# A change to a kernel

A Trainium2 kernel in raw Bass. Each change is traced through the code before it is run; then its result is given, and at the end why.

## The inputs

From the reference program:

~~~python
D_MODEL = 1024
BATCH = 1
SEQ = 256
DEPTH = 1
DEC_BATCH = 1
DEC_SEQ = 2048
PAST_LEN = 128
GRID_W = 64
EPS = 1e-6
N_HEADS = 8
N_KV_HEADS = 2
HEAD_DIM = 64
D_ATTN = N_HEADS * HEAD_DIM
D_KV = N_KV_HEADS * HEAD_DIM
Q_BLOCK = 128
ROPE_THETA = 10000.0
SSM_HEADS = 8
SSM_HEAD_DIM = 64
D_SSM = SSM_HEADS * SSM_HEAD_DIM
SSM_STATE = 64
SSM_GROUPS = 2
CONV_K = 5
CHUNK = 128
D_XBC = D_SSM + 2 * SSM_GROUPS * SSM_STATE
D_MIX = D_ATTN + D_SSM
D_IN_PROJ = D_ATTN + 2 * D_KV + D_SSM + D_XBC + 2 * SSM_HEADS
N_EGROUPS = 4
EXPERTS_PER_GROUP = 8
N_EXPERTS = N_EGROUPS * EXPERTS_PER_GROUP
TOP_K = 2
D_EXPERT = 512
MOE_BLOCK = 128
N_MOD = 6
kernel_name = "hymba_axial_gqa_bissd_hmoe_encoder"
~~~

The reference program's inputs, by name, type and shape:

~~~text
x_prompt: float32 [1, 256, 1024]
x_sample: float32 [1, 2048, 1024]
c_prompt: float32 [1, 1024]
c_sample: float32 [1, 1024]
w_ada: float32 [1, 1024, 6144]
b_ada: float32 [1, 6144]
norm1_g: float32 [1, 1024]
w_in: float32 [1, 1024, 2064]
q_norm_g: float32 [1, 64]
k_norm_g: float32 [1, 64]
attn_out_g: float32 [1, 512]
conv_w: float32 [1, 5, 1, 768]
conv_b: float32 [1, 768]
a_log: float32 [1, 2, 8]
dt_bias: float32 [1, 2, 8]
d_skip: float32 [1, 8]
ssm_norm_g: float32 [1, 512]
w_out: float32 [1, 1024, 1024]
norm2_g: float32 [1, 1024]
w_rg: float32 [1, 1024, 4]
b_rg: float32 [1, 4]
w_re: float32 [1, 4, 1024, 8]
b_re: float32 [1, 4, 8]
w1: float32 [1, 32, 1024, 512]
w3: float32 [1, 32, 1024, 512]
w2: float32 [1, 32, 512, 1024]
final_g: float32 [1024]
~~~

## The kernel

This version passes the check below. Parts that the changes do not touch are left out, as marked.

~~~python
import math
from contextlib import ExitStack
import numpy as np
import concourse.bass as bass
# ... lines 5 to 10 stand in the diff
P = 128
D = 1024
KC = D // P
S_PROMPT, S_SAMPLE = 256, 2048
T = S_PROMPT + S_SAMPLE
NT = T // P
NT0 = S_PROMPT // P
ST = 256
NST = T // ST
HD = 64
NH, NKV = 8, 2
# ... lines 22 to 24 left out
SSM_H, SSM_G, SSM_N = 8, 2, 64
D_SSM = 512
D_XBC = D_SSM + 2 * SSM_G * SSM_N
XC = D_XBC // P
# ... lines 29 to 32 left out
CONV_BASE = (4, 268)
CONV_W = CONV_BASE[1] + S_SAMPLE
NG, EG = 4, 8
NE = NG * EG
# ... lines 37 to 39 left out
def wait(eng, sem, value):
    if not (isinstance(value, int) and value <= 0):
        eng.wait_ge(sem, value)
def wait_alone(eng, sem, value, passed):
    if isinstance(value, int):
        wait(eng, sem, value)
    else:
        eng.wait_ge(sem, value)
        eng.sem_inc(passed, 1)
class Tally:
    def __init__(self, eng, sem):
        self.eng, self.sem, self.base, self.n = eng, sem, 0, 0
    def done(self, instruction):
        instruction.then_inc(self.sem, 1)
        self.n += 1
    def link(self, instruction):
        self.done(instruction)
        self.eng.wait_ge(self.sem, self.base + self.n)
    def here(self):
        return self.base + self.n
    def at(self, base):
        self.base, self.n = base, 0
def rows_of(vector, n, length, offset=0):
    return bass.AP(tensor=vector.tensor, offset=offset, ap=[[0, n], [1, length]])
def setup_phase(nc, I, S, R):
    ctx = ExitStack()
    with ctx:
        def sb(name, shape, dt=F32):
            return ctx.enter_context(nc.sbuf_tensor(name, shape, dt))
        def sem(name):
            return ctx.enter_context(nc.semaphore(name))
        NV = 16 + 8 + 8 + TAPS * XC + XC + 4 + 4
        rows = sb("small_rows", [NV, P])
# ... lines 73 to 84 left out
        zeroed, zero_out, dve_s = sem("zeroed"), S["pool_dma"]["zero_out"], sem("dve_setup")
        NJ = 6 * D // 512
        block = ctx.enter_context(nc.Block())
        @block.sync
        def _(sp):
            at = 0
            for src in ("c_prompt", "c_sample", "norm1_g", "norm2_g", "conv_w", "conv_b", "attn_out_g", "ssm_norm_g"):
# ... lines 92 to 96 left out
                sp.dma_start(rows[at:at + n, :], flat.rearrange("(r p) -> r p", p=P)).then_inc(rows_in, 16)
                at += n
            assert at == NV
            sp.dma_start(S["ident"][:, :], I["const_ident"]).then_inc(rows_in, 16)
# ... lines 101 to 109 left out
        @block.gpsimd
        def _(gp):
# ... lines 112 to 121 stand in the diff
        def _(pe):
            pe.wait_ge(rows_in, 16 * 10)
            nc.tensor.transpose(psum[:, 0, 0:NV], rows[:, :], S["ident"][0:NV, 0:NV]).then_inc(cols_ready, 1)
# ... lines 125 to 134 left out
            nc.tensor.transpose(psum[:, 3, 0:96], mrows[:, :], S["ident"][0:96, 0:96]).then_inc(mcols_ready, 1)
# ... lines 136 to 149 left out
            nc.vector.tensor_copy(S["cols"][:, :], psum[:, 0, 0:NV]).then_inc(cols_done, 1)
# ... lines 151 to 176 left out
def input_phase(nc, I, S, R):
    ctx = ExitStack()
    with ctx:
        def sb(name, shape, dt=F32):
            return ctx.enter_context(nc.sbuf_tensor(name, shape, dt))
        def sem(name):
# ... lines 183 to 189 stand in the diff
        qn = sb("qk_norm", [P, 2, NQK * HD])
        rot = sb("rotary_parts", [P, 4, NQK * HD // 2])
        qr = sb("qk_rotated", [P, 2, NQK * HD])
# ... lines 193 to 211 stand in the diff
        var_ready, rms_ready, qr_ready = sem("head_var_ready"), sem("head_rms_ready"), sem("qr_ready")
        q_turned, k_turned, q_staged, k_kept = sem("q_turned"), sem("k_turned"), sem("q_staged"), sem("k_kept")
        conv_ready, tail_ready = sem("conv_ready"), sem("tail_ready")
        act_own, dve_own = sem("act_own"), sem("dve_own")
        block = ctx.enter_context(nc.Block())
        conv_rows = R["conv"].rearrange("(c p) t -> p c t", p=P)
        SAMPLE_STEPS = range(1, NST)
        @block.sync
        def _(sp):
            def load_x(s, g):
                for j in range(2):
                    src = I["x_sample"][0, bass.ds((s - 1) * ST + j * P, P), :] if g else I["x_prompt"][0, j * P:(j + 1) * P, :]
                    wait_alone(sp, xhat_ready, s * 2 - 1 + j, S["passed"])
                    sp.dma_start(x[:, j, :], src).then_inc(x_in[j], 16)
            load_x(0, 0)
            sp.dma_start(rope[:, :, :, :], I["const_rope"]).then_inc(consts_in, 16)
            for h0, n, name in ((0, NH, "q_norm_g"), (NH, NKV, "k_norm_g")):
                src = bass.AP(tensor=I[name].tensor, offset=0, ap=[[0, P], [0, n], [1, HD]])
                sp.dma_start(gain[:, h0:h0 + n, :], src).then_inc(consts_in, 16)
            for s, p, g in steps(sp):
# ... lines 232 to 234 left out
                for j in range(2):
                    rows = bass.ds(s * ST + j * P, P)
# ... lines 237 to 255 stand in the diff
            gp.memset(raw[:, 0, :, 0:4], 0.0)
            gp.memset(raw[:, 1, :, 0:4], 0.0)
            gp.memset(tail[:, :, :], 0.0).then_inc(pool_zero, 1)
        @block.scalar
        def _(act):
            own = Tally(act, act_own)
# ... lines 262 to 271 stand in the diff
                wait(act, qr_ready, s * 2 + j - 1)
                act.activation(qk[:, j, 0:NH * HD], ps_o[:, 0, :], ACT.Copy).then_inc(q_taken, 1)
# ... lines 274 to 281 stand in the diff
                act.wait_ge(var_ready, s * 2 + j + 1)
                own.link(act.activation(hst[:, j, 1, :], hst[:, j, 0, :], ACT.Ln, scale=1.0 / HD, bias=S["eps"][:, :]))
                act.activation(hst[:, j, 2, :], hst[:, j, 1, :], ACT.Exp, scale=-0.5).then_inc(rms_ready, 1)
            def take_z(s, j):
                act.wait_ge(proj[2], s * 3 + j + 1)
                wait(act, z_out[j], s * 16)
                act.activation(zs[:, j, :], ps_o[:, 2, :], ACT.Copy).then_inc(z_staged, 1)
# ... lines 289 to 307 left out
        def _(pe):
# ... lines 309 to 313 left out
                    last = nc.tensor.transpose(ps_x[:, k, :], xhat[:, j, k * P:(k + 1) * P], S["ident"][:, :])
                last.then_inc(x_turned, 1)
            def project(p, j, r, parts):
                at = 0
# ... lines 318 to 334 left out
                    last = nc.tensor.transpose(ps_q[0:HD, h, :], qr[:, j, h * HD:(h + 1) * HD], S["ident"][:, :])
# ... lines 336 to 338 left out
                    last = nc.tensor.transpose(ps_k[0:HD, h, :], qr[:, j, (NH + h) * HD:(NH + h + 1) * HD], S["ident"][:, :])
# ... lines 340 to 362 left out
                pe.wait_ge(z_staged, s * 2 + 2)
                project_xbc(s, p, 2)
# ... lines 365 to 370 stand in the diff
                for k in range(KC):
                    last = nc.vector.tensor_scalar(n1T[:, p, k, j * P:(j + 1) * P], ps_x[:, k, :], S["nscale"][:, 0, g, k:k + 1],
                                                   S["nshift"][:, 0, g, k:k + 1], ALU.mult, ALU.add)
                last.then_inc(n1_ready, 1)
            def heads(s, g, j):
# ... lines 376 to 378 left out
                nc.vector.tensor_reduce(hst[:, j, 0, :], qn[:, j, :].rearrange("p (h d) -> p h d", h=NQK), AX.X,
                                        ALU.add).then_inc(var_ready, 1)
# ... lines 381 to 390 left out
                for part, half, fn in zip(parts, (0, 1, 1, 0), (0, 1, 0, 1)):
                    table = rope[:, bass.ds(t, 1), fn, :].rearrange("p o (a d) -> p o a d", a=2).to_broadcast([P, NQK, 2, HD // 4])
                    last = nc.vector.tensor_tensor(part, halves[:, :, :, half, :], table, ALU.mult)
                own.link(last)
                nc.vector.tensor_tensor(out[:, :, :, 0, :], parts[0], parts[1], ALU.subtract)
# ... lines 396 to 406 stand in the diff
                        wcol = S["cols"][:, 32 + tap * XC + c:33 + tap * XC + c]
                        if tap == 0:
                            bcol = S["cols"][:, 32 + TAPS * XC + c:33 + TAPS * XC + c]
# ... lines 410 to 415 left out
                last.then_inc(ready, 1)
# ... lines 417 to 420 left out
            affine(0, 0, 0, 1)
# ... lines 422 to 427 stand in the diff
                keep_qk(s, 1)
# ... lines 429 to 432 left out
                if g == 0 or last:
                    wait(dve, tail_ready, g)
# ... lines 435 to 442 stand in the diff
                assert own.n == (STEP if g and not last else FIRST), own.n
def query_tiles(eng, n):
# ... lines 445 to 452 left out
def attention_phase(nc, S, R, g):
# ... lines 454 to 587 stand in the diff
    GW = W // SSM_G
    HG = SSM_H // SSM_G
    ACS, EA, DT, DTDE, CD = range(5)
    with ctx:
        def sb(name, shape, dt=F32):
            return ctx.enter_context(nc.sbuf_tensor(name, shape, dt))
        def sem(name):
            return ctx.enter_context(nc.semaphore(name))
# ... lines 596 to 625 left out
        block = ctx.enter_context(nc.Block())
# ... lines 627 to 629 left out
        def _(sp):
            for name, dst, n in (("dt_bias", bias, N2), ("a_log", aneg, N2), ("d_skip", dskip, H)):
                sp.dma_start(dst[:, :], rows_of(I[name], P, n)).then_inc(smalls, 16)
            sp.dma_start(masks[:, :, :], I["const_masks"]).then_inc(smalls, 16)
            for a, b, col in spans:
                for c in range(XC):
                    dst = cT[:, a:b] if c == XC - 1 else xb[:, c, a:b]
                    sp.dma_start(dst, convv[:, c, col:col + b - a]).then_inc(loaded[0], 16)
# ... lines 638 to 653 left out
                nc.gpsimd.tensor_tensor(sacs[:, :, :], S["ident"][:, :].rearrange("p (o n) -> p o n", o=1).to_broadcast([P, N2, P]),
                                        stats[:, bass.ds(c, 1), ACS, :].rearrange("p o h -> p (o h)").rearrange("p (h o) -> p h o", o=1).to_broadcast([P, N2, P]),
                                        ALU.mult).then_inc(sacs_ready, 1)
# ... lines 657 to 730 left out
                    nc.tensor.transpose(b_x[:, n * P:(n + 1) * P], xs[:, p, n, :], S["ident"][:, :])
                wait(pe, cbm_ready, c)
                nc.tensor.transpose(b_c[:, 0:P], xs[:, p, 4, :], S["ident"][:, :])
# ... lines 734 to 870 left out
    ctx = ExitStack()
    H, W = SSM_H, D_SSM
# ... lines 873 to 875 left out
        def sb(name, shape, dt=F32):
            return ctx.enter_context(nc.sbuf_tensor(name, shape, dt))
        def sem(name):
            return ctx.enter_context(nc.semaphore(name))
# ... lines 880 to 889 left out
        yo_ready, yo_taken, carry_ready, g_ready, own_s, stored = (sem(n) for n in ("yo_ready", "yo_taken", "back_carry_ready", "gated_ready", "back_own", "gated_stored0"))
        stored = [stored, sem("gated_stored1")]
        block = ctx.enter_context(nc.Block())
        LAST = NT - 1
        @block.sync
        def _(sp):
            sp.dma_start(z[:, :, :], R["z"].rearrange("(c p) n -> p c n", p=P)).then_inc(z_in, 16)
            with sp.Fori(0, NT // 2) as i:
                for p in range(2):
                    wait_alone(sp, g_ready, i * 2 + p + 1, S["passed"])
                    sp.dma_start(R["mix"][bass.ds((i * -2 + (LAST - p)) * P, P), W:2 * W], ym[:, p, :]).then_inc(stored[p], 16)
            for p in range(2):
                sp.wait_ge(stored[p], 16 * NT // 2)
# ... lines 903 to 912 left out
        def _(act):
            act.wait_ge(z_in, 16)
            for k in range(2):
                half = slice(k * (NT // 2), (k + 1) * (NT // 2))
                act.activation(z[:, half, :], z[:, half, :], ACT.Silu).then_inc(z_ready, 1)
# ... lines 918 to 962 left out
    ctx = ExitStack()
    with ctx:
        def sb(name, shape, dt=F32):
            return ctx.enter_context(nc.sbuf_tensor(name, shape, dt))
        def sem(name):
            return ctx.enter_context(nc.semaphore(name))
# ... lines 969 to 982 left out
        junk = sb("squares_out", [P, D])
        st = sb("mix_stat", [P, 2, 3, 3])
        hs = sb("h_stat", [P, 2, 3])
        ps_m = ctx.enter_context(nc.psum_tensor("ps_mixT", [P, KC, P], F32))
        ps_n = ctx.enter_context(nc.psum_tensor("ps_n2T", [P, KC, P], F32))
        ps_o = ctx.enter_context(nc.psum_tensor("ps_out", [P, D], F32))
        ps_r = ctx.enter_context(nc.psum_tensor("ps_router", [P, 512], F32))
        consts_in = sem("consts_in_o")
        m_in, x_in, h_out, n2_out = ([sem(f"{n}{j}") for j in range(2)] for n in ("m_in", "res_in", "h_out", "n2_out"))
        rms_ready, mn_ready, m_turned, mT_ready, o_ready, o_taken = (sem(n) for n in ("mix_rms_ready", "mn_ready", "m_turned", "mT_ready", "o_ready", "o_taken_o"))
# ... lines 993 to 995 left out
        block = ctx.enter_context(nc.Block())
        SPANS = ((0, 512), (512, 768), (768, 1024))
        def is_last(t):
            return isinstance(t, int) and t == NT - 1
# ... lines 1000 to 1003 left out
            def load(t, p):
                wait_alone(sp, mn_ready, t - 1, S["passed"])
                sp.dma_start(m[:, p, :], R["mix"][bass.ds(t * P, P), :]).then_inc(m_in[p], 16)
                wait_alone(sp, h_ready, t - 1, S["passed"])
                src = I["x_sample"][0, bass.ds((t - NT0) * P, P), :] if group(t) else I["x_prompt"][0, t * P:(t + 1) * P, :]
                sp.dma_start(x[:, p, :], src).then_inc(x_in[p], 16)
# ... lines 1010 to 1065 left out
                    last = nc.tensor.transpose(ps_m[:, k, :], m[:, p, k * P:(k + 1) * P], S["ident"][:, :])
# ... lines 1067 to 1071 left out
                    last = nc.tensor.transpose(ps_n[:, k, :], n2[:, p, k * P:(k + 1) * P], S["ident"][:, :])
# ... lines 1073 to 1147 left out
    ctx = ExitStack()
# ... lines 1149 to 1151 left out
        def sb(name, shape, dt=F32):
            return ctx.enter_context(nc.sbuf_tensor(name, shape, dt))
        def sem(name):
            return ctx.enter_context(nc.semaphore(name))
# ... lines 1156 to 1175 left out
        block = ctx.enter_context(nc.Block())
        HT = NT // 2
        @block.sync
        def _(sp):
            sp.dma_start(rank_w[:, :], I["const_rank"]).then_inc(loaded, 16)
            sp.dma_start(ones[:, :], I["const_masks"][:, 2, :]).then_inc(loaded, 16)
            sp.dma_start(tables[:, :], rows_of(I["const_tables"], P, 12 + MB)).then_inc(loaded, 16)
# ... lines 1183 to 1195 left out
        def _(act):
            act.wait_ge(both, 1)
            act.activation(gk[:, 3], gk[:, 2], ACT.Exp).then_inc(act_s, 1)
            act.wait_ge(both, 2)
            act.activation(g1[:, 6, :], g1[:, 5, :], ACT.Exp).then_inc(act_s, 1)
# ... lines 1201 to 1284 left out
    ctx = ExitStack()
    MB = MAX_BLOCKS
    with ctx:
        def sb(name, shape, dt=F32):
            return ctx.enter_context(nc.sbuf_tensor(name, shape, dt))
        def sem(name):
            return ctx.enter_context(nc.semaphore(name))
# ... lines 1292 to 1309 left out
        block = ctx.enter_context(nc.Block())
# ... lines 1311 to 1315 left out
            def load(e, j):
                for dst, name in ((w1, "w1"), (w3, "w3"), (w2, "w2")):
                    src = I[name][0, bass.ds(e, 1), :, :].rearrange("o (k p) n -> p (o k) n", p=P)
                    n = D if name == "w2" else DE
                    sp.dma_start(dst[:, j, :].rearrange("p (k n) -> p k n", n=n), src).then_inc(w_in[j], 16)
# ... lines 1321 to 1361 left out
            def turn(b, j, i):
                pe.wait_ge(xg_in[j], i * 16 + 16)
                pe.wait_ge(xT_ready, b)
                for k in range(KC):
                    last = nc.tensor.transpose(ps_x[:, k, :], xg[:, j, k * P:(k + 1) * P], S["ident"][:, :])
                last.then_inc(turned, 1)
# ... lines 1368 to 1379 left out
                    last = nc.tensor.transpose(ps_h[:, c, :], hb[:, j, c * P:(c + 1) * P], S["ident"][:, :])
# ... lines 1381 to 1452 left out
def combine_phase(nc, I, S, R, O):
    ctx = ExitStack()
    with ctx:
        def sb(name, shape, dt=F32):
            return ctx.enter_context(nc.sbuf_tensor(name, shape, dt))
        def sem(name):
            return ctx.enter_context(nc.semaphore(name))
# ... lines 1460 to 1467 left out
        junk = sb("squares_end", [P, D])
        st = sb("end_stat", [P, 2, 3])
        consts_in = sem("consts_in_c")
        h_in, stored = ([sem(f"{n}{j}") for j in range(2)] for n in ("h_in_c", "stored_c"))
# ... lines 1472 to 1474 left out
        block = ctx.enter_context(nc.Block())
        def is_last(t):
            return isinstance(t, int) and t == NT - 1
# ... lines 1478 to 1480 left out
        def _(sp):
            def load(t, p):
                wait_alone(sp, res_ready, t - 1, S["passed"])
                sp.dma_start(h[:, p, :], R["h"][bass.ds(t * P, P), :]).then_inc(h_in[p], 16)
                wait_alone(sp, gated, t - 1, S["passed"])
                for k, dst in enumerate((ya, yb)):
                    sp.dma_start(dst[:, p, :], R["y"][bass.ds(t * P + k * T, P), :]).then_inc(y_in[p], 16)
# ... lines 1488 to 1491 left out
            for t, p in query_tiles(sp, NT):
# ... lines 1493 to 1495 left out
                dst = O["sample"][0, bass.ds((t - NT0) * P, P), :] if group(t) else O["prompt"][0, t * P:(t + 1) * P, :]
# ... lines 1497 to 1500 left out
        def _(gp):
            gp.wait_ge(consts_in, 48)
            for t, p in query_tiles(gp, NT):
                wait_alone(gp, summed, t + 1, S["passed"])
                wait_alone(gp, res_ready, t - 1, S["passed"])
                gp.tensor_tensor(yg[:, p, :], yb[:, p, :], gate[:, group(t), :], ALU.mult).then_inc(gated, 1)
        @block.scalar
        def _(act):
            own = Tally(act, act_own)
            def weigh(t, p):
                act.wait_ge(y_in[p], (t - p) * 16 + 32)
                act.wait_ge(ws_ready, t + 1)
                act.activation(ya[:, p, :], ya[:, p, :], ACT.Identity, scale=ws[:, p, 0:1]).then_inc(a_ready, 1)
# ... lines 1514 to 1523 left out
        def _(dve):
# ... lines 1525 to 1534 left out
            for t, p in query_tiles(dve, NT):
# ... lines 1536 to 1539 left out
                wait(dve, stored[p], (t - p) * 8)
                nc.vector.tensor_tensor(o[:, p, :], yg[:, p, :], h[:, p, :], ALU.add).then_inc(res_ready, 1)
# ... lines 1542 to 1545 left out
def clear_released(nc):
    numbers = sorted(nc.released_uncleared_semaphores)
    with nc.Block() as block:
        @block.gpsimd
        def _(gp):
            first = previous = numbers[0]
            for n in numbers[1:] + [None]:
                if n != previous + 1:
                    gp.sem_clear(range(first, previous + 1))
                    first = n
# ... lines 1556 to 1562 stand in the diff
    keep = ExitStack()
    with keep:
        def sb(name, shape, dt=F32, stack=keep):
            S[name] = stack.enter_context(nc.sbuf_tensor(name, shape, dt))
        S["passed"] = keep.enter_context(nc.semaphore("passed"))
        S["pool_dma"] = {n: keep.enter_context(nc.semaphore(n)) for n in (
            "zero_out", "scattered", "idx_in0", "idx_in1", "didx_in0", "didx_in1", "xg_in0", "xg_in1", "y_out0", "y_out1")}
        sb("ident", [P, P])
        sb("eps", [P, 1])
        sb("cols", [P, 16 + 8 + 8 + TAPS * XC + XC + 4 + 4])
        sb("nscale", [P, 2, 2, KC])
        sb("nshift", [P, 2, 2, KC])
        sb("dt_raw", [P, NT, 2 * SSM_H])
# ... lines 1576 to 1583 stand in the diff
                setup_phase(nc, I, S, R)
# ... lines 1585 to 1633 left out
~~~

## The check

Each version is built for the chip and then run in the instruction-level simulator with its race detector on. The run must end, and the outputs must be finite and agree with the reference within bounds. A version can fail by a data race, a semaphore race, a deadlock, NaN or inf, wrong values, a read of memory that it has not written, or a refusal by the build. The simulator fills memory that was never written with NaN and refuses most reads of bytes that still belong to an earlier tile.

## Change 1, to the kernel above

~~~diff
--- before.py
+++ after.py
@@ -5,6 +5,7 @@
 from concourse import mybir
 F32 = mybir.dt.float32
 I32 = mybir.dt.int32
+F32R = mybir.dt.float32r
 ALU = mybir.AluOpType
 ACT = mybir.ActivationFunctionType
 AX = mybir.AxisListType
@@ -112,10 +113,9 @@
             gp.memset(S["eps"][:, :], EPS).then_inc(zeroed, 1)
             gp.memset(S["empty_slots"][:, :, 0], 0).then_inc(zeroed, 1)
             gp.memset(S["empty_slots"][:, :, 1], 2 * T).then_inc(zeroed, 1)
-            gp.memset(S["v"][:, :, :, HD:HD + 1], 1.0).then_inc(zeroed, 1)
+            gp.wait_ge(zeroed, 3)
+            gp.memset(S["kT1"][HD:HD + 1, :, :].bitcast(F32), 1.0).then_inc(zeroed, 1)
             gp.wait_ge(zeroed, 4)
-            gp.memset(S["kT"][HD:HD + 1, :, :], 1.0).then_inc(zeroed, 1)
-            gp.wait_ge(zeroed, 5)
             gp.dma_start(R["row_ids"].rearrange("(p b) o -> p b o", p=P), S["empty_slots"][:, :, :]).then_inc(zero_out, 16)
             gp.wait_ge(zero_out, 16)
         @block.tensor
@@ -183,7 +183,6 @@
             return ctx.enter_context(nc.semaphore(name))
         x = sb("x_tiles", [P, 2, D])
         xhat = sb("xhat", [P, 2, D])
-        junk = sb("squares", [P, D])
         stat = sb("norm_stat", [P, 2, 3])
         n1T = sb("n1T", [P, 2, KC, ST])
         qk = sb("qk_raw", [P, 2, NQK * HD])
@@ -193,19 +192,20 @@
         hst = sb("head_stat", [P, 2, 3, NQK])
         rope = sb("rope_tables", [P, S_SAMPLE // P, 2, HD // 2])
         gain = sb("qk_gain", [P, NQK, HD])
-        qTs = sb("qT_stage", [HD, 2, NH, P])
+        qTs = sb("qT_stage", [P, NH, P])
         zs = sb("z_stage", [P, 2, 512])
         raw = sb("conv_in", [P, 2, XC, ST + TAPS - 1])
         tail = sb("conv_tail", [P, XC, 6])
-        conv = sb("conv_out", [P, 2, XC, ST])
+        conv = sb("conv_out", [P, XC, ST])
         tconv = sb("conv_tail_out", [P, XC, 2])
         ps_x = ctx.enter_context(nc.psum_tensor("ps_x", [P, KC, P], F32))
         ps_q = ctx.enter_context(nc.psum_tensor("ps_qT", [P, NH, P], F32))
         ps_k = ctx.enter_context(nc.psum_tensor("ps_kT", [P, 4, P], F32))
         ps_o = ctx.enter_context(nc.psum_tensor("ps_proj", [P, 3, 512], F32))
         consts_in, pool_zero = sem("consts_in"), sem("pool_zero")
-        x_in, z_out, q_out = ([sem(f"{n}{j}") for j in range(2)] for n in ("x_in", "z_out", "q_out"))
-        conv_stored, tail_stored = [sem("conv_stored0"), sem("conv_stored1")], sem("tail_stored")
+        x_in, z_out = ([sem(f"{n}{j}") for j in range(2)] for n in ("x_in", "z_out"))
+        q_out = sem("q_out")
+        conv_stored, tail_stored, kq_own = sem("conv_stored"), sem("tail_stored"), sem("qk_split")
         xhat_ready, x_turned, n1_ready = sem("xhat_ready"), sem("x_turned"), sem("n1_ready")
         proj = [sem(f"proj_ready{r}") for r in range(3)]
         q_taken, k_taken, z_staged, raw_ready = sem("q_taken"), sem("k_taken"), sem("z_staged"), sem("raw_ready")
@@ -237,19 +237,18 @@
                     wait_alone(sp, z_staged, s * 2 + j + 1, S["passed"])
                     sp.dma_start(R["z"][rows, :], zs[:, j, :]).then_inc(z_out[j], 16)
                     wait_alone(sp, q_staged, s * 2 + j + 1, S["passed"])
-                    sp.dma_start(R["qT"][:, :, rows], qTs[:, j, :, :]).then_inc(q_out[j], 16)
+                    sp.dma_start(R["qT"][:, :, rows], qTs[:, :, :]).then_inc(q_out, 16)
                 wait_alone(sp, conv_ready, s + 1, S["passed"])
                 col = (s - 1) * ST + (CONV_BASE[1] - 2) if g else CONV_BASE[0] - 2
-                sp.dma_start(conv_rows[:, :, bass.ds(col, ST)], conv[:, p, :, :]).then_inc(conv_stored[p], 16)
+                sp.dma_start(conv_rows[:, :, bass.ds(col, ST)], conv[:, :, :]).then_inc(conv_stored, 16)
                 if g == 0 or last:
                     end = CONV_W if g else CONV_BASE[0] + S_PROMPT
                     sp.wait_ge(tail_ready, g + 1)
                     sp.dma_start(conv_rows[:, :, end - 2:end], tconv[:, :, :]).then_inc(tail_stored, 16)
             sp.wait_ge(tail_stored, 32)
-            sp.wait_ge(conv_stored[0], 16 * (NST // 2 + 1))
-            sp.wait_ge(conv_stored[1], 16 * (NST // 2))
+            sp.wait_ge(conv_stored, 16 * NST)
+            sp.wait_ge(q_out, 16 * NT)
             for j in range(2):
-                sp.wait_ge(q_out[j], 16 * NST)
                 sp.wait_ge(z_out[j], 16 * NST)
         @block.gpsimd
         def _(gp):
@@ -262,10 +261,10 @@
             PROLOGUE, STEP = 6, 8
             def norm(s, j):
                 act.wait_ge(x_in[j], (s + 1) * 16)
-                own.link(act.activation(junk[:, :], x[:, j, :], ACT.Square, accum_out=stat[:, j, 0:1]))
+                wait(act, x_turned, s * 2 + j - 1)
+                own.link(act.activation(xhat[:, j, :], x[:, j, :], ACT.Square, accum_out=stat[:, j, 0:1]))
                 own.link(act.activation(stat[:, j, 1:2], stat[:, j, 0:1], ACT.Ln, scale=1.0 / D, bias=S["eps"][:, :]))
                 own.link(act.activation(stat[:, j, 2:3], stat[:, j, 1:2], ACT.Exp, scale=-0.5))
-                wait(act, x_turned, s * 2 + j - 1)
                 act.activation(xhat[:, j, :], x[:, j, :], ACT.Identity, scale=stat[:, j, 2:3]).then_inc(xhat_ready, 1)
             def take_q(s, j):
                 act.wait_ge(proj[0], s * 3 + j + 1)
@@ -274,8 +273,8 @@
             def take_kv(s, j):
                 act.wait_ge(proj[1], s * 3 + j + 1)
                 act.activation(qk[:, j, NH * HD:], ps_o[:, 1, 0:NKV * HD], ACT.Copy)
-                act.activation(S["v"][:, bass.ds(s * 2 + j, 1), :, 0:HD],
-                               ps_o[:, 1, 128:256].rearrange("p (a h d) -> p a h d", a=1, h=NKV), ACT.Copy)
+                act.activation(S["v"][:, bass.ds(s * 2 + j, 1), :],
+                               ps_o[:, 1, 128:256].rearrange("p (a d) -> p a d", a=1), ACT.Copy)
                 act.activation(S["dt_raw"][:, bass.ds(s * 2 + j, 1), :],
                                ps_o[:, 1, 256:272].rearrange("p (a h) -> p a h", a=1), ACT.Copy).then_inc(k_taken, 1)
             def head_rms(s, j):
@@ -365,6 +364,7 @@
         @block.vector
         def _(dve):
             own = Tally(dve, dve_own)
+            split = Tally(dve, kq_own)
             PROLOGUE, FIRST, STEP = 1, 17, 13
             def affine(s, p, g, j):
                 dve.wait_ge(x_turned, s * 2 + j + 1)
@@ -396,11 +396,15 @@
                 nc.vector.tensor_tensor(out[:, :, :, 1, :], parts[2], parts[3], ALU.add).then_inc(qr_ready, 1)
             def keep_qk(s, j):
                 dve.wait_ge(q_turned, s * 2 + j + 1)
-                wait(dve, q_out[j], s * 16)
-                nc.vector.tensor_copy(qTs[:, j, :, :], ps_q[0:HD, :, :]).then_inc(q_staged, 1)
+                wait(dve, q_out, s * 32 + j * 16)
+                split.link(nc.vector.tensor_copy(qTs[0:HD, :, :].bitcast(F32R), ps_q[0:HD, :, :]))
+                nc.vector.tensor_tensor(qTs[HD:P, :, :].bitcast(F32R), ps_q[0:HD, :, :], qTs[0:HD, :, :], ALU.subtract).then_inc(q_staged, 1)
                 dve.wait_ge(k_turned, s * 2 + j + 1)
-                nc.vector.tensor_scalar(S["kT"][0:HD, :, bass.ds(s * ST + j * P, P)], ps_k[0:HD, 0:NKV, :], 1.0, None,
-                                        ALU.mult).then_inc(k_kept, 1)
+                cols = bass.ds(s * ST + j * P, P)
+                nc.vector.tensor_scalar(S["kT1"][0:HD, :, cols], ps_k[0:HD, 0:NKV, :], 1.0, None, ALU.mult)
+                split.link(nc.vector.tensor_scalar(S["kT2"][0:HD, :, cols], ps_k[0:HD, 0:NKV, :], 1.0, None, ALU.mult))
+                nc.vector.tensor_tensor(S["kT2"][HD:P, :, cols], ps_k[0:HD, 0:NKV, :], S["kT2"][0:HD, :, cols].bitcast(F32),
+                                        ALU.subtract).then_inc(k_kept, 1)
             def convolve(dst, src, n, ready):
                 for tap in range(TAPS):
                     for c in range(XC):
@@ -422,6 +426,7 @@
             for s, p, g in steps(dve):
                 last = isinstance(s, int) and s == NST - 1
                 own.at(PROLOGUE + FIRST + (s - 1) * STEP if g else PROLOGUE)
+                split.at(s * 4)
                 heads(s, g, 0)
                 keep_qk(s, 0)
                 heads(s, g, 1)
@@ -435,8 +440,8 @@
                     own.link(nc.vector.tensor_copy(tail[:, :, 0:4], raw[:, p, :, ST:ST + 4]))
                 else:
                     own.link(nc.vector.tensor_copy(raw[:, 1 - p, :, 0:4], raw[:, p, :, ST:ST + 4]))
-                wait(dve, conv_stored[p], (s - p) * 8)
-                convolve(conv[:, p], raw[:, p], ST, conv_ready)
+                wait(dve, conv_stored, s * 16)
+                convolve(conv, raw[:, p], ST, conv_ready)
                 if g == 0 or last:
                     wait(dve, tail_stored, g * 16)
                     convolve(tconv, tail, 2, tail_ready)
@@ -454,134 +459,257 @@
     first = NT0 * g
     NQ = (NT - NT0) if g else NT0
     KT = NQ
-    PART = min(1024, KT * P)
+    GQ = NH // NKV
+    W = GQ * P
+    PART = min(512, KT * P)
     H = KT * P // PART
-    NM, NS = NH * H, NKV * KT
-    GQ = NH // NKV
-    PR = 4
+    NM = NH * H
+    HALF = KT // 2
+    NS = NKV * HALF
+    R4 = 4
+    M_STEPS = max(1, NS * 3 // 4)
+    ROW_STEP = NS - 2 if NS > 4 else NS - 1
+    D_PV, D_OT, D_SUMS, D_INV, D_TURN, D_OUT = range(3, 9) if HALF > 5 else [1] * 6
+    AFTER_LAST = range(NS, NS + D_OUT)
     ctx = ExitStack()
     with ctx:
         def sb(name, shape, dt=F32):
             return ctx.enter_context(nc.sbuf_tensor(f"{name}_{g}", shape, dt))
         def sem(name):
             return ctx.enter_context(nc.semaphore(f"{name}_{g}"))
-        q = sb("q_and_max", [HD + 1, 2, NH, P])
+        v2 = sb("v_parts", [P, KT, NKV, 2, HD], F32R)
+        qm = sb("q_for_max", [P, 2, NH, P], F32R)
+        qh = sb("q_rounded_twice", [P, 2, NH, P], F32R)
+        ql = sb("q_rest_and_max", [HD + 1, 2, NH, P], F32R)
         mx = sb("part_max", [P, 2, NH, H])
         nm = sb("neg_max", [P, 2, NH])
-        pT = sb("probs", [P, PR, GQ, P])
-        rs = sb("sum_inverse", [P, 2, GQ])
+        pf = sb("probs", [P, R4, 2 * W])
+        ph = sb("probs_rounded", [P, R4, 2 * W], F32R)
+        pl = sb("probs_rest", [P, R4, 2 * W], F32R)
+        acc = sb("prob_sums", [P, NKV, 2 * W])
+        accf = sb("prob_sums_folded", [P, NKV, GQ, P])
+        oT = sb("attn_T", [P, NKV, GQ, P])
+        den = sb("denominators", [P, NKV, 2, GQ])
+        ot = sb("attn_half", [P, NKV, GQ, HD])
         ob = sb("attn_rows", [P, 2, NH, HD])
-        ps_m = ctx.enter_context(nc.psum_tensor(f"ps_max_{g}", [P, 2, 1024], F32))
-        ps_s = ctx.enter_context(nc.psum_tensor(f"ps_scores_{g}", [P, 2, 512], F32))
-        ps_o = ctx.enter_context(nc.psum_tensor(f"ps_attn_{g}", [P, NKV, 512], F32))
-        q_in, stored = [sem("q_in0"), sem("q_in1")], [sem("attn_stored0"), sem("attn_stored1")]
+        ps_m = ctx.enter_context(nc.psum_tensor(f"ps_max_{g}", [P, 2, 512], F32))
+        ps_s = ctx.enter_context(nc.psum_tensor(f"ps_scores_{g}", [P, 2, 1024], F32))
+        ps_o = ctx.enter_context(nc.psum_tensor(f"ps_attn_{g}", [P, NKV, GQ, P], F32))
+        qm_in, q_in, stored = ([sem(f"{n}{j}") for j in range(2)] for n in ("qm_in", "q_in", "attn_stored"))
         m_scores, m_taken, nm_ready, row_ready, q_ready = sem("m_scores"), sem("m_taken"), sem("nm_ready"), sem("row_ready"), sem("q_ready")
-        scores, exp_done, pv_done, o_taken = (sem("scores"), sem("exp_done"), sem("pv_done"), sem("o_taken"))
-        rs_ready = sem("rs_ready")
+        scores, exp_done, ph_ready, pl_ready, pv_done, acc_done = (
+            sem(n) for n in ("scores", "exp_done", "ph_ready", "pl_ready", "pv_done", "acc_done"))
+        acc_ready, oT_ready, sums_turned, den_ready, o_turned, o_taken = (
+            sem(n) for n in ("acc_ready", "oT_ready", "sums_turned", "den_ready", "o_turned", "o_taken"))
+        den_summed, o_steps, v_hi, v_lo = sem("den_summed"), sem("o_steps"), sem("v_hi"), sem("v_lo")
+        v_tiles = S["v"][:, first:first + KT, :].rearrange("p k (a d) -> p k a d", a=NKV)
         block = ctx.enter_context(nc.Block())
         def is_last(t):
             return isinstance(t, int) and t == NQ - 1
+        def late(t, p, step, delay):
+            back = -((step - delay) // NS) if step < delay else 0
+            n = step - delay + back * NS
+            if n >= NS or (isinstance(t, int) and t - back < 0):
+                return None
+            return t - back, (p + back) % 2, n
+        def slot(p, n):
+            return (p * NS + n) % R4
+        def last_of_group(n):
+            return (n + 1) % HALF == 0
         @block.sync
         def _(sp):
+            def load(dst, t, hi, done):
+                rows = slice(0, HD) if hi else slice(HD, P)
+                sp.dma_start(dst.bitcast(F32), R["qT"][rows, :, bass.ds((t + first) * P, P)]).then_inc(done, 16)
+            def load_for_max(t, p):
+                for r in (slice(0, HD), slice(HD, P)):
+                    load(qm[r, p, :, :], t, True, qm_in[p])
             def load_q(t, p):
-                wait_alone(sp, pv_done, (t - 1) * NS, S["passed"])
-                sp.dma_start(q[0:HD, p, :, :], R["qT"][:, :, bass.ds((t + first) * P, P)]).then_inc(q_in[p], 16)
+                for r in (slice(0, HD), slice(HD, P)):
+                    load(qh[r, p, :, :], t, True, q_in[p])
+                load(ql[0:HD, p, :, :], t, False, q_in[p])
+            load_for_max(0, 0)
             load_q(0, 0)
+            load_for_max(1, 1)
             for t, p in query_tiles(sp, NQ):
                 if not is_last(t):
+                    wait_alone(sp, scores, t * NS, S["passed"])
                     load_q(t + 1, 1 - p)
-                wait_alone(sp, o_taken, t * NKV + NKV, S["passed"])
-                sp.dma_start(R["mix"][bass.ds((t + first) * P, P), 0:NH * HD],
-                             ob[:, p, :, :].rearrange("p h d -> p (h d)")).then_inc(stored[p], 16)
+                if not (isinstance(t, int) and t >= NQ - 2):
+                    wait_alone(sp, m_scores, (t + 1) * NM, S["passed"])
+                    load_for_max(t + 2, p)
+                if not (isinstance(t, int) and t == 0):
+                    wait_alone(sp, o_taken, t * NKV, S["passed"])
+                    sp.dma_start(R["mix"][bass.ds((t + first - 1) * P, P), 0:NH * HD],
+                                 ob[:, 1 - p, :, :].rearrange("p h d -> p (h d)")).then_inc(stored[1 - p], 16)
+            sp.wait_ge(o_taken, NQ * NKV)
+            sp.dma_start(R["mix"][(NQ + first - 1) * P:(NQ + first) * P, 0:NH * HD], ob[:, 1, :, :].rearrange("p h d -> p (h d)")).then_inc(stored[1], 16)
             for p in range(2):
                 sp.wait_ge(stored[p], 16 * NQ // 2)
         @block.tensor
         def _(pe):
-            kT, v = S["kT"], S["v"]
-            def maxima(t, p):
-                pe.wait_ge(q_in[p], (t - p) * 8 + 16)
-                wait(pe, q_ready, t)
-                for h in range(NH):
-                    for half in range(H):
-                        n = h * H + half
-                        wait(pe, m_taken, t * NM + n - 1)
-                        for c in range(0, PART, 512):
-                            w = min(512, PART)
-                            k0 = first * P + half * PART + c
-                            last = nc.tensor.matmul(ps_m[:, n % 2, c:c + w], q[0:HD, p, h, :], kT[0:HD, h // GQ, k0:k0 + w],
-                                                    start=True, stop=True)
-                        last.then_inc(m_scores, 1)
+            kT1, kT2 = S["kT1"], S["kT2"]
+            def maximum(t, p, n):
+                h, part = divmod(n, H)
+                if n == 0:
+                    pe.wait_ge(qm_in[p], (t - p) * 16 + 32)
+                    wait(pe, q_ready, t)
+                wait(pe, m_taken, t * NM + n - 1)
+                k0 = first * P + part * PART
+                nc.tensor.matmul(ps_m[:, n % 2, 0:PART], qm[:, p, h, :], kT2[:, h // GQ, k0:k0 + PART],
+                                 start=True, stop=True).then_inc(m_scores, 1)
             def row(t, p):
                 pe.wait_ge(nm_ready, t + 1)
                 for h in range(NH):
-                    last = nc.tensor.matmul(ps_m[HD:HD + 1, 0, h * P:(h + 1) * P], nm[:, p, h:h + 1], S["ident"][:, :],
+                    last = nc.tensor.matmul(ps_m[HD:HD + 1, h // 4, (h % 4) * P:(h % 4 + 1) * P], nm[:, p, h:h + 1], S["ident"][:, :],
                                             start=(h % 4 == 0), stop=(h % 4 == 3), skip_group_check=True)
                 last.then_inc(row_ready, 1)
-            def weigh(t, kv, k):
-                m = kv * KT + k
-                pe.wait_ge(exp_done, t * NS + m + 1)
-                if k == 0:
+            def score(t, p, n):
+                kv, k = n // HALF, 2 * (n % HALF)
+                if n == 0:
+                    pe.wait_ge(q_in[p], (t - p) * 24 + 48)
+                    pe.wait_ge(q_ready, t + 1)
+                wait(pe, exp_done, t * NS + n - 1)
+                heads = slice(kv * GQ, (kv + 1) * GQ)
+                for u in range(2):
+                    cols = slice((first + k + u) * P, (first + k + u + 1) * P)
+                    out = ps_s[:, n % 2, u * W:(u + 1) * W]
+                    nc.tensor.matmul(out, kT2[:, kv, cols], qh[:, p, heads, :], start=True, stop=False)
+                    last = nc.tensor.matmul(out, kT1[:, kv, cols], ql[:, p, heads, :], start=False, stop=True)
+                last.then_inc(scores, 1)
+            def weigh(t, p, n):
+                kv, k = n // HALF, 2 * (n % HALF)
+                if n % HALF == 0:
                     wait(pe, o_taken, t * NKV + kv - 1)
+                pe.wait_ge(pl_ready, t * NS + n + 1)
+                for u in range(2):
+                    for part in (ph, pl):
+                        last = nc.tensor.matmul(ps_o[:, kv, :, :], v2[:, k + u, kv, :, :], part[:, slot(p, n), u * W:(u + 1) * W],
+                                                start=(k == 0 and u == 0 and part is ph), stop=(k == KT - 2 and u == 1 and part is pl))
+                last.then_inc(pv_done, 1)
+            def turn(src, kv, ready, done, count):
+                pe.wait_ge(ready, count)
                 for h in range(GQ):
-                    last = nc.tensor.matmul(ps_o[:, kv, h * (HD + 1):(h + 1) * (HD + 1)], pT[:, m % PR, h, :], v[:, first + k, kv, :],
-                                            start=(k == 0 and h == 0), stop=(k == KT - 1 and h == GQ - 1), skip_group_check=True)
-                last.then_inc(pv_done, 1)
-            def attend(t, p, kv, after):
-                for k in range(KT):
-                    m = kv * KT + k
-                    wait(pe, exp_done, t * NS + m - 1)
-                    nc.tensor.matmul(ps_s[:, m % 2, :], kT[:, kv, (first + k) * P:(first + k + 1) * P], q[:, p, kv * GQ:(kv + 1) * GQ, :],
-                                     start=True, stop=True).then_inc(scores, 1)
-                    if k >= 1:
-                        weigh(t, kv, k - 1)
-                    if k == KT // 2:
-                        after()
-                weigh(t, kv, KT - 1)
-            maxima(0, 0)
+                    last = nc.tensor.transpose(ps_o[:, kv, h, :], src[:, kv, h, :], S["ident"][:, :])
+                last.then_inc(done, 1)
+            def follow(t, p, step):
+                if at := late(t, p, step, D_PV):
+                    weigh(*at)
+                if (at := late(t, p, step, D_SUMS)) and last_of_group(at[2]):
+                    kv = at[2] // HALF
+                    pe.wait_ge(oT_ready, at[0] * NKV + kv + 1)
+                    turn(accf, kv, acc_ready, sums_turned, at[0] * NKV + kv + 1)
+                if (at := late(t, p, step, D_TURN)) and last_of_group(at[2]):
+                    kv = at[2] // HALF
+                    turn(oT, kv, den_ready, o_turned, at[0] * NKV + kv + 1)
+            for n in range(NM):
+                maximum(0, 0, n)
             row(0, 0)
+            pe.wait_ge(v_lo, 1)
             for t, p in query_tiles(pe, NQ):
-                pe.wait_ge(q_ready, t + 1)
-                attend(t, p, 0, lambda: None)
-                if not is_last(t):
-                    maxima(t + 1, 1 - p)
-                attend(t, p, 1, (lambda: row(t + 1, 1 - p)) if not is_last(t) else lambda: None)
+                for n in range(NS):
+                    score(t, p, n)
+                    if not is_last(t):
+                        for m in range(n * NM // M_STEPS, min(NM, (n + 1) * NM // M_STEPS)):
+                            maximum(t + 1, 1 - p, m)
+                    follow(t, p, n)
+                    if n == ROW_STEP and not is_last(t):
+                        row(t + 1, 1 - p)
+            for step in AFTER_LAST:
+                follow(NQ - 1, 1, step)
         @block.scalar
         def _(act):
             def take_row(t, p):
                 act.wait_ge(row_ready, t + 1)
-                act.activation(q[HD:HD + 1, p, :, :], ps_m[HD:HD + 1, 0, :].rearrange("p (h n) -> p h n", h=NH), ACT.Copy).then_inc(q_ready, 1)
+                act.activation(ql[HD:HD + 1, p, :, :], ps_m[HD:HD + 1, :, :].rearrange("p b (h n) -> p (b h) n", n=P), ACT.Copy).then_inc(q_ready, 1)
+            def exponent(t, p, n):
+                act.wait_ge(scores, t * NS + n + 1)
+                wait(act, pl_ready, t * NS + n + 1 - R4)
+                wait(act, acc_done, t * NS + n + 1 - R4)
+                act.activation(pf[:, slot(p, n), :], ps_s[:, n % 2, :], ACT.Exp).then_inc(exp_done, 1)
+                wait(act, pv_done, t * NS + n + 1 - R4)
+                act.wait_ge(exp_done, t * NS + n + 1)
+                act.activation(ph[:, slot(p, n), :], pf[:, slot(p, n), :], ACT.Copy).then_inc(ph_ready, 1)
+            def follow(t, p, step):
+                if (at := late(t, p, step, D_OT)) and last_of_group(at[2]):
+                    kv = at[2] // HALF
+                    act.wait_ge(pv_done, at[0] * NS + at[2] + 1)
+                    wait(act, o_turned, (at[0] - 1) * NKV + kv + 1)
+                    act.activation(oT[:, kv, :, :], ps_o[:, kv, :, :], ACT.Copy).then_inc(oT_ready, 1)
+            act.activation(v2[:, :, :, 0, :], v_tiles, ACT.Copy).then_inc(v_hi, 1)
             take_row(0, 0)
             for t, p in query_tiles(act, NQ):
-                for m in range(NS):
-                    act.wait_ge(scores, t * NS + m + 1)
-                    wait(act, pv_done, t * NS + m + 1 - PR)
-                    act.activation(pT[:, m % PR, :, :], ps_s[:, m % 2, :].rearrange("p (h n) -> p h n", h=GQ), ACT.Exp).then_inc(exp_done, 1)
-                    if m == KT + KT // 2 and not is_last(t):
+                for n in range(NS):
+                    exponent(t, p, n)
+                    follow(t, p, n)
+                    if n == ROW_STEP and not is_last(t):
                         take_row(t + 1, 1 - p)
+            for step in AFTER_LAST:
+                follow(NQ - 1, 1, step)
         @block.vector
         def _(dve):
-            own = Tally(dve, rs_ready)
-            def maxima(t, p):
-                for n in range(NM):
-                    dve.wait_ge(m_scores, t * NM + n + 1)
-                    nc.vector.tensor_reduce(mx[:, p, n // H, n % H:n % H + 1], ps_m[:, n % 2, 0:PART], AX.X, ALU.max).then_inc(m_taken, 1)
-                dve.wait_ge(m_taken, t * NM + NM)
-                wait(dve, row_ready, t - 1)
-                nc.vector.tensor_reduce(nm[:, p, :], mx[:, p, :, :], AX.X, ALU.max, negate=True).then_inc(nm_ready, 1)
+            def maximum(t, p, n):
+                dve.wait_ge(m_scores, t * NM + n + 1)
+                nc.vector.tensor_reduce(mx[:, p, n // H, n % H:n % H + 1], ps_m[:, n % 2, 0:PART], AX.X, ALU.max).then_inc(m_taken, 1)
+                if n == NM - 1:
+                    dve.wait_ge(m_taken, t * NM + NM)
+                    wait(dve, row_ready, t - 1)
+                    nc.vector.tensor_reduce(nm[:, p, :], mx[:, p, :, :], AX.X, ALU.max, negate=True).then_inc(nm_ready, 1)
+            def rest(t, p, n):
+                dve.wait_ge(ph_ready, t * NS + n + 1)
+                wait(dve, pv_done, t * NS + n + 1 - R4)
+                nc.vector.tensor_tensor(pl[:, slot(p, n), :], pf[:, slot(p, n), :], ph[:, slot(p, n), :].bitcast(F32),
+                                        ALU.subtract).then_inc(pl_ready, 1)
+            def inverse(t, kv):
+                dve.wait_ge(sums_turned, t * NKV + kv + 1)
+                nc.vector.tensor_reduce(den[:, kv, 0, :], ps_o[:, kv, :, :], AX.X, ALU.add).then_inc(den_summed, 1)
+                dve.wait_ge(den_summed, t * NKV + kv + 1)
+                nc.vector.reciprocal(den[:, kv, 1, :], den[:, kv, 0, :]).then_inc(den_ready, 1)
             def take(t, p, kv):
-                dve.wait_ge(pv_done, t * NS + (kv + 1) * KT)
+                dve.wait_ge(o_turned, t * NKV + kv + 1)
                 wait(dve, stored[p], (t - p) * 8)
-                heads = ps_o[:, kv, 0:GQ * (HD + 1)].rearrange("p (h d) -> p h d", h=GQ)
-                own.link(nc.vector.reciprocal(rs[:, kv, :].rearrange("p (h o) -> p h o", o=1), heads[:, :, HD:HD + 1]))
-                nc.vector.tensor_tensor(ob[:, p, kv * GQ:(kv + 1) * GQ, :], heads[:, :, 0:HD],
-                                        rs[:, kv, :].rearrange("p (h o) -> p h o", o=1).to_broadcast([P, GQ, HD]), ALU.mult).then_inc(o_taken, 1)
-            maxima(0, 0)
+                out = ob[:, p, kv * GQ:(kv + 1) * GQ, :]
+                nc.vector.tensor_copy(ot[:, kv, :, :], ps_o[:, kv, :, HD:P]).then_inc(o_steps, 1)
+                dve.wait_ge(o_steps, (t * NKV + kv) * 2 + 1)
+                nc.vector.tensor_tensor(ot[:, kv, :, :], ps_o[:, kv, :, 0:HD], ot[:, kv, :, :], ALU.add).then_inc(o_steps, 1)
+                dve.wait_ge(o_steps, (t * NKV + kv) * 2 + 2)
+                nc.vector.tensor_tensor(out, ot[:, kv, :, :],
+                                        den[:, kv, 1, :].rearrange("p (h o) -> p h o", o=1).to_broadcast([P, GQ, HD]), ALU.mult).then_inc(o_taken, 1)
+            def follow(t, p, step):
+                if (at := late(t, p, step, D_INV)) and last_of_group(at[2]):
+                    inverse(at[0], at[2] // HALF)
+                if (at := late(t, p, step, D_OUT)) and last_of_group(at[2]):
+                    take(at[0], at[1], at[2] // HALF)
+            for n in range(NM):
+                maximum(0, 0, n)
+            dve.wait_ge(v_hi, 1)
+            nc.vector.tensor_tensor(v2[:, :, :, 1, :], v_tiles, v2[:, :, :, 0, :].bitcast(F32), ALU.subtract).then_inc(v_lo, 1)
             for t, p in query_tiles(dve, NQ):
-                own.at(t * NKV)
-                take(t, p, 0)
-                if not is_last(t):
-                    maxima(t + 1, 1 - p)
-                take(t, p, 1)
+                for n in range(NS):
+                    if not is_last(t):
+                        for m in range(n * NM // M_STEPS, min(NM, (n + 1) * NM // M_STEPS)):
+                            maximum(t + 1, 1 - p, m)
+                    rest(t, p, n)
+                    follow(t, p, n)
+            for step in AFTER_LAST:
+                follow(NQ - 1, 1, step)
+        @block.gpsimd
+        def _(gp):
+            for t, p in query_tiles(gp, NQ):
+                for n in range(NS):
+                    kv = n // HALF
+                    gp.wait_ge(exp_done, t * NS + n + 1)
+                    if n % HALF == 0:
+                        wait(gp, acc_ready, (t - 1) * NKV + kv + 1)
+                        nc.gpsimd.tensor_copy(acc[:, kv, :], pf[:, slot(p, n), :]).then_inc(acc_done, 1)
+                    else:
+                        gp.wait_ge(acc_done, t * NS + n)
+                        nc.gpsimd.tensor_tensor(acc[:, kv, :], acc[:, kv, :], pf[:, slot(p, n), :], ALU.add).then_inc(acc_done, 1)
+                    if last_of_group(n):
+                        gp.wait_ge(acc_done, t * NS + n + 1)
+                        wait(gp, sums_turned, (t - 1) * NKV + kv + 1)
+                        nc.gpsimd.tensor_tensor(accf[:, kv, :, :].rearrange("p h q -> p (h q)"), acc[:, kv, 0:W], acc[:, kv, W:2 * W],
+                                                ALU.add).then_inc(acc_ready, 1)
 def ssm_phase(nc, I, S, R):
     ctx = ExitStack()
     H, N2, W = SSM_H, 2 * SSM_H, D_SSM
@@ -1556,7 +1684,7 @@
                 previous = n if n is not None else previous
 def program(nc, I, O):
     R = {name: nc.dram_tensor(f"scratch_{name}", shape, dt).ap() for name, shape, dt in (
-        ("mod", (2, 6 * D), F32), ("qT", (HD, NH, T), F32), ("z", (T, 512), F32), ("conv", (D_XBC, CONV_W), F32),
+        ("mod", (2, 6 * D), F32), ("qT", (P, NH, T), F32), ("z", (T, 512), F32), ("conv", (D_XBC, CONV_W), F32),
         ("mix", (T, D), F32), ("h", (T, D), F32), ("n2", (T, D), F32),
         ("y", (2 * T, D), F32), ("row_ids", ((MAX_BLOCKS + 1) * P, 2), I32))}
     S = {}
@@ -1576,8 +1704,9 @@
         sb("empty_slots", [P, MAX_BLOCKS + 1, 2], I32)
         mixer = ExitStack()
         with mixer:
-            sb("kT", [HD + 1, NKV, T], stack=mixer)
-            sb("v", [P, NT, NKV, HD + 1], stack=mixer)
+            sb("kT1", [HD + 1, NKV, T], F32R, stack=mixer)
+            sb("kT2", [P, NKV, T], F32R, stack=mixer)
+            sb("v", [P, NT, NKV * HD], stack=mixer)
             with ExitStack() as first:
                 sb("w_in", [P, KC, D_PROJ], stack=first)
                 S["w_in_loaded"] = first.enter_context(nc.semaphore("w_in_loaded"))
~~~

### Trace

1. The diff in order.
   - `F32R` is added.
   - Setup: the `v` ones column is gone, `kT1` row 64 is memset, and `zeroed` ends at 4.
   - Input buffers: `junk` is dropped. `qTs` becomes one [128,8,128] buffer holding rounded q above its remainder. `conv` and `q_out` become single.
   - Input stores: `conv_stored` and `q_out` totals change.
   - `norm`: Square writes `xhat`, and the `x_turned` wait moves up.
   - `take_kv`: `v` becomes [P,NT,128].
   - `keep_qk`: `split`, `kT1` and `kT2` are new.
   - `convolve` waits on the single semaphore.
   - Attention is rewritten: two-part F32R products, four-slot `pf/ph/pl`, Pool sums, and delayed steps through `late`.
   - `R["qT"]` has 128 rows; `kT1`, `kT2` and `v` are reallocated.

2. Setup. Does the count still meet its waits? Three memsets give 3, `gp.wait_ge(zeroed, 3)` passes, the row memset gives 4, and the next wait is 4. Waits on `zeroed` in left-out lines cannot be checked. Row 64 of `kT1` is the only row `keep_qk` leaves unwritten, and 1.0 needs no rounding.

3. `norm`. Could Square overwrite `xhat` that PE still reads? The wait `s * 2 + j - 1` equals (s-1)*2+j+1, the transpose of the previous tile in that half. s=0 needs none; s=1, j=0 needs 1; s=8, j=1 needs 16. Square is linked, as are Ln and Exp, before Identity rewrites `xhat`. `xhat_ready` rises only on Identity. The link count stays at three.

4. Single q buffer. Tile i=2s+j waits for `q_out` at 16i: 0, 16, ..., 272. SP issues store i after `q_staged` reaches i+1, which already needed store i-1 complete, so two stores never share the count. The end wait is 16*18. Conv waits s*16 and ends at 144, with one store in flight likewise.

5. `keep_qk`. There are two links per call and two calls per step, and `split.at(s * 4)` agrees: s=0 waits 1,2,3,4 and s=8 waits 33..36. The remainder is subtracted only after the linked rounding copy; `kT2` follows the same pattern. `q_staged` and `k_kept` sit on the last PSUM readers, so PE cannot refill early. Each subtract has one PSUM and one SBUF input, both starting at partition 0, which meets the Trainium skill's limit of one PSUM tensor input per VectorE instruction. `own.n` is untouched.

6. Space in the input phase. Listed tiles total about 87,176 bytes, `w_in` 66,048 (D_PROJ taken as 2064), `kT1`+`kT2` 36,864, `v` 9,216, and the listed persistent tiles about 2.9 KB: roughly 202,000 of about 212,800. Setup's total cannot be formed because its tiles are left out. Attention g=1 adds about 113 KB after `w_in` is gone. PSUM is 2+4+2 banks, exactly eight.

7. Loads in attention. g=1: NQ=16, KT=16, HALF=8, NS=16, H=4, NM=32, M_STEPS=12, ROW_STEP=14. `qm_in[p]` gains 32 per use, and the wait (t-p)*16+32 gives 32, 32, 64. `q_in[p]` gains 48; the wait gives 48, 48, 96. `load_q(t+1)` waits `scores` t*NS, when tile t-1 has finished with that half. `load_for_max(t+2)` waits for all maxima of tile t. Does t+2 run past 15? The guard works only on integer t. `query_tiles` is left out, so whether tile 14 is an integer is unsettled.

8. Max row. Maxima alternate banks; PE waits `m_taken` n-1 (n-2 read), and DVE reads the other bank. `row` waits `nm_ready`, after every reduction, and starts a group at h=0 and h=4, one per bank. `take_row` reads both banks; the next maxima wait `q_ready`. The b,h merge has strides 512=4*128, so it is regular. Row 64 holds the negative maximum against the ones row; rounding it cancels in the quotient.

9. Arithmetic. `kT2`·`qh` gives (khi+klo)·qhi, and `kT1`·`ql` gives khi·qlo minus the maximum; the missing term is klo·qlo. `ps_o` holds the two v halves in rows 0:64 and 64:128; after the turn `take` adds them. `accf` folds both key tiles of `acc`, and the transposed sum over X gives the denominator. Each accumulation opens with `ph` at k=0,u=0 and closes with `pl` at k=14,u=1.

10. Ring slots. exp n=4 reuses slot 0 after `pl_ready`, `acc_done` and, before `ph`, `pv_done` reach 1. `pl` also waits `pv_done`. At t=1, n=0 the waits are 13, meaning entry 12, which is slot 0. For g=0, NS=2, slots are p*2+n, and `late` flips p with the tile. These hold.

11. Could `ps_o` collide? Bank kv passes from weigh to ACT (`pv_done`), to PE sums (`oT_ready`), DVE reduce (`sums_turned`), PE turn (`den_ready`), DVE take (`o_turned`), then the next weigh at `o_taken` t*NKV+kv-1. Each hand-over carries a semaphore, and the other kv is in another bank, so the bank × quadrant collision rule in the Trainium skill is respected.

12. Is there a cycle? g=1, kv0 ends at n=7: weigh at step 10, oT 11, sums 12, inverse 13, turn 14, take 15; the next weigh comes at step 3 of the following tile. kv1 takes at step 7 of that tile, before weigh n=8 at step 11. exp n needs pv of n-4, issued at step n-1. PE score n needs exp n-2, and at n=0 also `q_in` and `q_ready`. DVE step n starts with maxima PE issues in its own step n. At the end, steps 16..23 drain n=13..15 and the last take. g=0: all delays are 1; PE at step 1 issues score 1, weigh 0, sums and turn, while ACT runs exp 1 before oT and DVE runs rest 1 before inverse. No engine waits on its own later work.

13. Pool accumulation. n=0 copies after the previous `acc_ready`; n=1..7 each wait the preceding `acc_done`; the fold waits the last one and the earlier `sums_turned`. That supplies a semaphore wait between these dependent Pool instructions. No operand is in PSUM.

14. Outputs and F32R operands. SP stores tile t-1 at `o_taken` t*NKV, and the final store waits 32; `take` waits `stored[p]` (t-p)*8, i.e. two tiles back. `o_steps` runs 1,2 then 3,4. F32R tiles come from F32R-typed outputs, or from same-size DMAs of values already rounded. `v2` is ready through `v_hi` and `v_lo` before any weigh. The Trainium skill does not say whether K=65 is legal in float32r.

15. Forecast. The riskiest access is the thrice reused `ps_o` bank, closed by the `oT_ready`, `den_ready` and `o_taken` waits. Nothing printed fails; setup space, the unseen tile iterator and builder rules for F32R remain the doubts. A pass is expected.

Verdict before the run: it passes the check (chance of passing: 74 in 100).

### Result

The version passed the check.

## Why change 1 passed

A near version deadlocked:

~~~text
DeadlockException: Deadlock detected!
simulate(): machine quiescent with 18 timeline(s) still parked — deadlock:
  core 0 I-2735: parked on SemWait { wait: SyncWait { sync_type: semaphore, id: 182, ant_name: Some("o_taken_0"), wait_mode: sem_ge_imm, wait_value: Some(2), wait_reg: None }, receive_overhead_ns: 0 }
  core 0 I-2827: parked on SemWait { wait: SyncWait { sync_type: semaphore, id: 182, ant_name: Some("o_taken_0"), wait_mode: sem_ge_imm, wait_value: Some(1), wait_reg: None }, receive_overhead_ns: 12 }
[cut]
~~~

From that version to this one:

~~~diff
--- before.py
+++ after.py
@@ -470,5 +470,5 @@
     M_STEPS = max(1, NS * 3 // 4)
     ROW_STEP = NS - 2 if NS > 4 else NS - 1
-    D_PV, D_OT, D_SUMS, D_INV, D_TURN, D_OUT = 3, 4, 5, 6, 7, 8
+    D_PV, D_OT, D_SUMS, D_INV, D_TURN, D_OUT = range(3, 9) if HALF > 5 else [1] * 6
     AFTER_LAST = range(NS, NS + D_OUT)
     ctx = ExitStack()
@@ -702,5 +702,5 @@
                     if n % HALF == 0:
                         wait(gp, acc_ready, (t - 1) * NKV + kv + 1)
-                        nc.gpsimd.tensor_scalar(acc[:, kv, :], pf[:, slot(p, n), :], 1.0, None, ALU.mult).then_inc(acc_done, 1)
+                        nc.gpsimd.tensor_copy(acc[:, kv, :], pf[:, slot(p, n), :]).then_inc(acc_done, 1)
                     else:
                         gp.wait_ge(acc_done, t * NS + n)
~~~

The place most likely to break is the prompt group, where `HALF` is 1 and `NS` is 2. PE reuses each `ps_o` bank once per tile: weigh for t=1, kv=0 waits `o_taken` at `t * NKV + kv - 1` = 1. That count needs the take of tile 0, which needs two PE turns on that bank.

The near version used delays 3 to 8 for both groups. In the drain loop at step 3, `follow` calls `weigh` for t=1, n=0 first. The sums turn of tile 0 stands behind it in the same call, and the output turn comes at step 5. PE's queue is in order, so PE waits for work placed after its own wait. The message shows a park on `o_taken_0` at 1, a value that only this wait asks for in the printed code, and one at 2, likely SP's `wait_alone(sp, o_taken, t * NKV` at t=1. The list is cut and names no engines.

`range(3, 9) if HALF > 5 else [1] * 6` makes every delay 1 here. Tile 0's kv=0 turns and take then fall in its step 1, before the weigh at step 1 of tile 1. With `HALF` 8 the take falls at step 15 and the next weigh at 19.

The deciding rule, that a wait must not precede its producer on one queue, comes from the code's order. The `tensor_copy` edit does not touch this wait.

The trace in hindsight. The forecast was right, and step 12 decided it: pv 10, oT 11, sums 12, inverse 13, turn 14, take 15, next weigh 16+3=19 recount correctly. For the prompt group it ordered step 1 but did not work the reuse by tile 1; that also holds. Step 14's list of F32R writers omits the F32 memset of `kT1` row 64, which step 2 had covered. Step 6 rested on an assumed `D_PROJ` and on unprinted tiles, and step 7 on the left-out `query_tiles`. The pass settles the space, iterator and F32R build doubts as far as the checker goes; K=65 in float32r on the chip is not run.

To carry over. When a pipeline is given fixed step delays, run the shortest loop: on PE's in-order queue, the wait before a PSUM bank is next filled must come after every earlier turn of that bank that the awaited take needs.
